# A change to a kernel

A Trainium2 kernel in Tile. Each change is traced through the code before it is run; then its result is given, and at the end why.

## The inputs

From the reference program:

~~~python
D_MODEL = 1024
BATCH = 1
SEQ = 512
DEPTH = 2
N_META = 16
POOL_WIDTH = D_MODEL // 2
POOL_WINDOWS = (2, 4, 8, 16)
POOL_GROUPS = len(POOL_WINDOWS)
POOL_GROUP_DIM = POOL_WIDTH // POOL_GROUPS
N_HEADS = 8
QK_NOPE_DIM = 64
QK_ROPE_DIM = 32
QK_HEAD_DIM = QK_NOPE_DIM + QK_ROPE_DIM
V_HEAD_DIM = 64
MLA_WIDTH = N_HEADS * V_HEAD_DIM
KV_LORA_RANK = 256
Q_LORA_RANK = 768
ROPE_THETA = 10000.0
NORM_EPS = 1e-6
Q_BLOCK = 128
MASK_VALUE = -1e30
IN_SPLITS = (POOL_WIDTH, POOL_WIDTH, Q_LORA_RANK, KV_LORA_RANK, QK_ROPE_DIM, MLA_WIDTH, D_MODEL, D_MODEL)
D_IN = sum(IN_SPLITS)
IN_SPLIT_POINTS = tuple(int(v) for v in np.cumsum(IN_SPLITS)[:-1])
kernel_name = "hybrid_pool_mla_gated_trunk"
_drawn_inputs = setup_inputs
def setup_inputs(seed: int = 0) -> dict:
    key = jax.random.key(seed)
    ks = jax.random.split(key, 18)
    f32 = jnp.float32
    def nrm(k, shape, scale):
        return jax.random.normal(k, shape, f32) * scale
    def gain(k, shape):
        return 1.0 + 0.02 * jax.random.normal(k, shape, f32)
    x = jax.random.normal(ks[0], (BATCH, SEQ, D_MODEL), f32)
    offset = jax.random.randint(ks[1], (BATCH, 1), 0, 4096, dtype=jnp.int32)
    positions = offset + jnp.arange(SEQ, dtype=jnp.int32)[None, :]
    return {
        "x": x,
        "positions": positions,
        "meta_tokens": nrm(ks[2], (N_META, D_MODEL), 1.0),
        "norm_gain": gain(ks[3], (DEPTH, D_MODEL)),
        "w_in": nrm(ks[4], (DEPTH, D_MODEL, D_IN), D_MODEL ** -0.5),
        "pool_w_group": nrm(ks[5], (DEPTH, POOL_GROUPS, POOL_GROUP_DIM, POOL_GROUP_DIM), POOL_GROUP_DIM ** -0.5),
        "pool_scale": gain(ks[6], (DEPTH, POOL_WIDTH)),
        "pool_w_up": nrm(ks[7], (DEPTH, POOL_WIDTH, D_MODEL), POOL_WIDTH ** -0.5),
        "q_a_norm_gain": gain(ks[8], (DEPTH, Q_LORA_RANK)),
        "kv_a_norm_gain": gain(ks[9], (DEPTH, KV_LORA_RANK)),
        "w_q_b": nrm(ks[10], (DEPTH, Q_LORA_RANK, N_HEADS * QK_HEAD_DIM), Q_LORA_RANK ** -0.5),
        "w_kv_b": nrm(ks[11], (DEPTH, KV_LORA_RANK, N_HEADS * (QK_NOPE_DIM + V_HEAD_DIM)), KV_LORA_RANK ** -0.5),
        "q_norm_gain": gain(ks[12], (DEPTH, QK_HEAD_DIM)),
        "k_norm_gain": gain(ks[13], (DEPTH, QK_HEAD_DIM)),
        "mla_w_up": nrm(ks[14], (DEPTH, MLA_WIDTH, D_MODEL), MLA_WIDTH ** -0.5),
        "w_out": nrm(ks[15], (DEPTH, D_MODEL, D_MODEL), (D_MODEL * 2 * DEPTH) ** -0.5),
    }
def setup_inputs(seed=0):
    import zlib
    import numpy as np
    out = dict(_drawn_inputs(seed))
    spreads = {}
    factors = {'meta_tokens': 3.559,
     'norm_gain': 8.0,
     'pool_scale': 8.0,
     'q_a_norm_gain': 8.0,
     'kv_a_norm_gain': 8.0,
     'q_norm_gain': 8.0,
     'k_norm_gain': 8.0}
    for name, (base, spread) in spreads.items():
        noise = np.random.default_rng([zlib.crc32(name.encode()), seed]).standard_normal(out[name].shape)
        drawn = base * np.exp(spread * noise) if base else spread * noise
        out[name] = __import__('jax').numpy.asarray(drawn.astype(out[name].dtype))
    for name, factor in factors.items():
        out[name] = (out[name] * factor).astype(out[name].dtype)
    return out
~~~

## The kernel

This version passes the check below. Parts that the changes do not touch are left out, as marked.

~~~python
import math
from contextlib import ExitStack
import numpy as np
import concourse.bass as bass
import concourse.tile as tile
from concourse import mybir
from concourse._compat import with_exitstack
F32 = mybir.dt.float32
F32R = mybir.dt.float32r
BF16 = mybir.dt.bfloat16
I32 = mybir.dt.int32
AF = mybir.ActivationFunctionType
ALU = mybir.AluOpType
AX = mybir.AxisListType
AP = bass.AP
P = 128
DEPTH = 2
D = 1024
SEQ = 512
NM = 16
T = SEQ + NM
HALF = T // 2
W = 528
WU = 544
H = 8
QK = 96
EPS = 1e-6
NEG = -1e30
TWO_PI = 2.0 * math.pi
SWAP = [i ^ 16 for i in range(32)]
MAGIC = float(1.5 * 2.0 ** 23)
MT_CKV = 0
MT_U = 2
MT_ZP = 6
MT_CQ = 10
MT_GP = 16
MT_ZM = 24
MT_GM = 28
C_ID, C_MASK = 0, 128
C_IK, C_IR = 256, 272
C_KPE, C_CQ = 284, 292
C_MM, C_VBD, C_INVF, C_CNT = 300, 316, 324, 325
N_CONST = 389
G_H, G_CKV, G_CQ, G_QN, G_QR, G_KN, G_KR, G_PS = 0, 8, 10, 16, 17, 18, 19, 20
N_GAIN = 24
FILL = (2950.0, 2850.0)
RESERVE = ("gm5", "gm5")
LAG = 2000.0
SPL = 240
RET = 12500.0
WARM = 8
def cut(v, bits):
    m, e = math.frexp(v)
    return math.ldexp(math.floor(math.ldexp(m, bits)), e - bits)
PI_A = cut(TWO_PI, 10)
PI_B = cut(TWO_PI - PI_A, 10)
PI_C = float(np.float32(TWO_PI - PI_A - PI_B))
@with_exitstack
def trunk(ctx, tc, xT, xrow, mrow, pos, win, wkr, wqb, wkb, wvb, wgr, wpu, wmu, wout, gains, const, yT):
    nc = tc.nc
    pe, act, dve, gp, sp = nc.tensor, nc.scalar, nc.vector, nc.gpsimd, nc.sync
    cp = ctx.enter_context(tc.tile_pool(name="cp", bufs=1))
    sl = ctx.enter_context(tc.tile_pool(name="sl", bufs=1))
    wp = ctx.enter_context(tc.tile_pool(name="wp", bufs=2))
    tp = ctx.enter_context(tc.tile_pool(name="tp", bufs=2))
    sm = ctx.enter_context(tc.tile_pool(name="sm", bufs=1))
    dp = ctx.enter_context(tc.tile_pool(name="dp", bufs=1, space=bass.MemoryType.DRAM))
    pp = ctx.enter_context(tc.tile_pool(name="pp", bufs=1, space=bass.MemoryType.PSUM))
    uid = [0]
    def nm(s):
        uid[0] += 1
        return f"{s}_{uid[0]}"
    def slot(tag, dt=F32, bufs=1, w=W):
        return sl.tile([P, w], dt, tag=tag, name=nm(tag), bufs=bufs)
    def tmp(w=W):
        return tp.tile([P, w], F32, tag="tmp", name=nm("tmp"), bufs=3)
    def sqt():
        return tp.tile([P, HALF], F32, tag="sq", name=nm("sq"), bufs=14)
    def mmt():
        return pp.tile([P, 512], F32, tag="mm", name=nm("mm"), bufs=4)
    def sct():
        return pp.tile([P, 512], F32, tag="S", name=nm("S"), bufs=3)
    FULL = [(0, HALF), (HALF, T)]
    XTOK = [(NM, T)]
    cst = cp.tile([P, N_CONST], F32, name="cst")
    gn = cp.tile([P, DEPTH * N_GAIN], F32, name="gn")
    xb = cp.tile([P, 8, W], F32, name="xb")
    early = []
    def fetch(src, n, raw, eng):
        eng.dma_start(raw[:, :n], src)
        return raw
    def rawt():
        return wp.tile([P, 512], F32, tag="raw", name=nm("raw"), bufs=3)
    early.append(slot("rinv"))
    act.dma_start(early[0][:, 0:512], win[0, MT_CKV, :, 0:512])
    first = sp.dma_start(gn, gains)
    sp.dma_start(xb[:, 0, :T], xT[:, 0, :])
    early.append(fetch(win[0, MT_CKV + 1, :, 0:512], 512, rawt(), sp))
    sp.dma_start(xb[:, 1, :T], xT[:, 1, :])
    xt = [xb[:, k] for k in range(8)]
    warm = cp.tile([P, 1], F32, name="warm")
    gp.memset(warm, 0.0)
    act.activation(warm, warm, AF.Copy)
    posb = slot("u3", I32)
    ident = cst[:, C_ID:C_ID + P]
    ones = cp.tile([P, P], F32, name="ones")
    dve.memset(ones, 1.0)
    wps = pp.tile([P, 512], F32, tag="o", name="wps", bufs=1)
    for i in range(WARM):
        pe.matmul(wps[:, 0:P], ones, ones, start=True, stop=True)
    maskw = cp.tile([P, 512], BF16, name="maskw")
    gp.memset(maskw[:, :512 - P], 0.0)
    identr = cp.tile([P, P], F32R, name="identr")
    def other_loads(made):
        for k in range(2, 8):
            behind(sp.dma_start(xb[:, k, :T], xT[:, k, :]), made)
            if k in (3, 4):
                raw = rawt()
                behind(sp.dma_start(raw, win[0, MT_CKV + k - 3, :, 512:1024]), made)
                early.append(raw)
        behind(sp.dma_start(cst, const), made)
        behind(sp.dma_start(posb[:, :T], pos.partition_broadcast(P)), made)
        dve.tensor_copy(maskw[:, 512 - P:], cst[:, C_MASK:C_MASK + P])
        dve.tensor_copy(identr, ident)
    tcos = cp.tile([P, T], F32, name="tcos")
    tsin = cp.tile([P, T], F32, name="tsin")
    qhl = [[cp.tile([P, T], F32R, name=f"qhl{i}{j}") for j in range(2)] for i in range(2)]
    for j in range(2):
        gp.memset(qhl[0][j][96:128, :].bitcast(F32), 0.0)
        gp.memset(qhl[1][j][32:64, :].bitcast(F32), 0.0)
    vt = cp.tile([P, 4, H, P], F32R, name="vt")
    class Gemm:
        def __init__(self, name, src, width, evac=None, xs=None, segs=None, body=None):
            self.name, self.src, self.width, self.alloc = name, src, width, mmt
            self.evac, self.xs, self.segs, self.body = evac, xs, segs, body
            self.spare = False
    loads = [0]
    def wload(src, n, spare):
        raw = early.pop(0) if early else fetch(src, n, rawt(), sp)
        loads[0] += 1
        pool, th, tl, nb = (tp, "th", "tl", 2) if loads[0] <= 2 or spare else (wp, "whi", "wlo", 3)
        hi = pool.tile([P, W if pool is tp else 512], F32R, tag=th, name=nm("whi"), bufs=nb)
        lo = pool.tile([P, W if pool is tp else 512], F32R, tag=tl, name=nm("wlo"), bufs=nb)
        act.activation(hi[:, :n], raw[:, :n], AF.Copy)
        dve.tensor_sub(lo[:, :n], raw[:, :n], hi[:, :n].bitcast(F32))
        return hi, lo
    def mm3(out, wh, wl, xh, xl, start, stop):
        pe.matmul(out, wh, xh, start=start, stop=False)
        pe.matmul(out, wh, xl, start=False, stop=False)
        newest[0] = pe.matmul(out, wl, xh, start=False, stop=stop)
    newest = [None]
    plan = []
    done = set()
    def stream():
        flat = [(g_, c) for g_ in plan for c in range(0, g_.width, 512)]
        flat[1], flat[2] = flat[2], flat[1]
        def load(i):
            g_, c = flat[i]
            n = min(512, g_.width - c)
            return wload(g_.src[:, c:c + n], n, g_.spare)
        ahead = []
        for i in range(4):
            ahead.append(load(i))
            yield 0.0
        for i, (g_, c) in enumerate(flat):
# ... lines 166 to 171 left out
            else:
                xs = g_.xs()
                K = len(xs)
# ... lines 175 to 194 left out
    def step():
        c = next(main, None)
        if c is None:
            flush()
            return False
        clk[0] += c
        while pend and pend[0][0] <= clk[0]:
            pend.pop(0)[1]()
        return True
    def after(ns, fn):
        pend.append((clk[0] + ns, fn))
        pend.sort(key=lambda e: e[0])
    def flush():
        while pend:
            pend.pop(0)[1]()
    def upto(name):
        while name not in done:
            if not step():
                break
    due = [None]
    def fill(ns, limit):
        if due[0] is None:
            due[0] = clk[0]
        due[0] += ns
        while clk[0] < due[0] and limit not in done and step():
            pass
    def fill_now(ns):
        end = clk[0] + ns
        while clk[0] < end and step():
            pass
    def split(hi, lo, src, a, b):
        act.activation(hi[:, a:b], src, AF.Copy)
        return dve.tensor_sub(lo[:, a:b], src, hi[:, a:b].bitcast(F32))
    def follow(ins, other):
        tc.add_manual_dep(ins.ins, other.ins.name,
                          mybir.DependencyInfo(mybir.DependencyClass.NoSync, mybir.DependencyReason.SCHED_ONLY))
    def behind(ins, other):
        tc.add_manual_dep(ins.ins, other.ins.name,
                          mybir.DependencyInfo(mybir.DependencyClass.Sync, mybir.DependencyReason.DATA))
    def newton(y, a, t):
        dve.tensor_single_scalar(y.bitcast(I32), a.bitcast(I32), 1, op=ALU.logical_shift_right)
        dve.tensor_scalar(y.bitcast(I32), y.bitcast(I32), -1.0, float(0x5F3759DF), op0=ALU.mult, op1=ALU.add)
        dve.tensor_scalar(a, a, -0.5, None, op0=ALU.mult)
        for _ in range(3):
            dve.tensor_mul(t, y, y)
            dve.tensor_mul(t, t, a)
            dve.scalar_tensor_tensor(out=y, in0=t, scalar=1.5, in1=y, op0=ALU.add, op1=ALU.mult)
# ... lines 242 to 254 left out
    scr = dp.tile([P, 8, SEQ], F32, name="scr")
    nsr = [dp.tile([4, T], F32, name=f"nsr{l}") for l in range(DEPTH)]
    ndr = [dp.tile([3, T], F32, name=f"ndr{l}") for l in range(DEPTH)]
    ksr = [dp.tile([H, T], F32, name=f"ksr{l}") for l in range(DEPTH)]
    kdr = [dp.tile([H, T], F32, name=f"kdr{l}") for l in range(DEPTH)]
    hbuf = [(slot(f"hh{k}", F32R), slot(f"hl{k}", F32R)) for k in range(8)]
    class Layer:
# ... lines 262 to 275 left out
        def g(self, c):
            return gn[:, self.l * N_GAIN + c:self.l * N_GAIN + c + 1]
        def split_h(self, k):
            gk, x = self.g(G_H + k), self.xt[k]
            hh, hl = self.hs[k]
            for a, b in FULL if (self.l, k) == (0, 0) else [(0, T)]:
                made = act.activation(hh[:, a:b], x[:, a:b], AF.Copy, scale=gk)
                self.made[k] = self.made[k] or made
                dve.scalar_tensor_tensor(out=hl[:, a:b], in0=x[:, a:b], scalar=gk, in1=hh[:, a:b].bitcast(F32),
                                         op0=ALU.mult, op1=ALU.subtract)
        def square_x(self, k):
            self.xsq[k] = slot(f"cq{4 + k}" if k < 4 else f"q{k}")
            made = act.activation(self.xsq[k][:, :T], self.xt[k][:, :T], AF.Square)
            for w in (1, 2):
                if k % (2 * w) == 2 * w - 1:
                    d, e = self.xsq[k - 2 * w + 1], self.xsq[k + 1 - w]
                    gp.tensor_add(d[:, :T], d[:, :T], e[:, :T])
        def row_sums(self):
            sx = sm.tile([P, 2, 5], F32, tag="sx", name=nm("sx"))
# ... lines 295 to 314 left out
        def norm_sums(self):
# ... lines 316 to 329 left out
            for k in range(0, len(runs), 2):
                for s, (a, b) in enumerate(FULL):
                    for ps, t, m, start, stop in runs[k:k + 2]:
                        g = 64 * s + 32 * (m % 2)
                        mm = pe.matmul(ps[g:g + 32, :HALF], ones[:, 0:32], t[:, a:b], start=start, stop=stop,
                                       tile_position=(0, g))
                        if t is not self.csq[1]:
                            behind(mm, self.csq_last)
            self.kr_sums()
            sums = tmp()
            for s, (a, b) in enumerate(FULL):
                if self.l:
                    act.activation(sums[0:64, a:b], px[64 * s:64 * s + 64, :HALF], AF.Copy)
                dve.tensor_copy(sums[64:128, a:b], pc[64 * s:64 * s + 64, :HALF])
            raw, norms = nsr[self.l], ndr[self.l]
            if self.l:
                sp.dma_start(raw, sums[0:97:32, 0:T])
            else:
                sp.dma_start(raw[2:4], sums[64:97:32, 0:T])
                for _ in rows:
                    pass
            C = T // 16
            parts = lambda d: d.rearrange("i (s c) -> s i c", c=C)
            fill_now(2600)
            nq = sm.tile([16, 4, C], F32, tag="nq", name=nm("nq"))
            na, nt, ny = (sm.tile([16, n, C], F32, tag=t, name=nm(t)) for t, n in (("na2", 2), ("nt2", 2), ("ny2", 3)))
            sp.dma_start(nq, parts(raw))
            dve.tensor_scalar(na[:, 0, :], nq[:, 0, :], 1.0 / D, EPS, op0=ALU.mult, op1=ALU.add)
            dve.scalar_tensor_tensor(out=na[:, 0, :], in0=nq[:, 1, :], scalar=1.0 / D, in1=na[:, 0, :],
                                     op0=ALU.mult, op1=ALU.add)
            dve.tensor_scalar(na[:, 1, :], na[:, 0, :], EPS, None, op0=ALU.mult)
            dve.tensor_scalar(ny[:, 2, :], na[:, 1, :], EPS, None, op0=ALU.mult)
            for m in range(2):
                dve.scalar_tensor_tensor(out=na[:, 1, :], in0=nq[:, 2 + m, :], scalar=1.0 / 256,
                                         in1=na[:, 1, :], op0=ALU.mult, op1=ALU.add)
            newton(ny[:, 0:2, :], na, nt)
            sp.dma_start(parts(norms), ny)
            self.inv, self.cinv = slot("rinv"), slot("q1")
            fill_now(RET / 2)
# ... lines 369 to 371 left out
            for i, d in enumerate((self.inv, self.cinv)):
                behind(sp.dma_start(d[:, 0:T], norms[i:i + 1, :].partition_broadcast(P)), newest[0])
            self.st = [sct(), sct()]
        def columns(self, i):
            c = sm.tile([P, 5], F32, tag=f"col{i}", name=nm("col"))
            row = ndr[self.l][i]
            behind(sp.dma_start(c[:, 0:4], row[NM:T].rearrange("(j p) -> p j", p=P)), newest[0])
            behind(sp.dma_start(c[:, 4:5], row[0:NM].rearrange("(a m b) -> a m b", a=1, b=1).to_broadcast([8, NM, 1])), newest[0])
            return c
        def ev_ckv(self, m):
            def ev(ps, a, b):
                if a == 0:
                    self.cs[m] = (slot("kh", F32R, bufs=2), slot("kl", F32R, bufs=2))
                    self.csq[m] = slot(f"q{2 * m}")
                ch, cl = self.cs[m]
                gc = self.g(G_CKV + m)
                act.activation(ch[:, a:b], ps, AF.Copy, scale=gc)
                dve.scalar_tensor_tensor(out=cl[:, a:b], in0=ps, scalar=gc, in1=ch[:, a:b].bitcast(F32),
                                         op0=ALU.mult, op1=ALU.subtract)
                self.csq_last = act.activation(self.csq[m][:, a:b], ps, AF.Square)
            return ev
        def kr_load(self):
            self.wk = slot("kn3")
            behind(sp.dma_start(self.wk[:, 0:256], wkr[self.l]), newest[0])
            v = self.wk[:, 0:256].rearrange("p (k m) -> p k m", k=8)
            g = gn[:, self.l * N_GAIN + G_H:self.l * N_GAIN + G_H + 8]
            gp.tensor_mul(v, v, g.unsqueeze(2).to_broadcast([P, 8, 32]))
        def kr_sums(self):
            self.kp = slot("kp")
            for a, b in FULL:
                ps = sct()
                for k in range(8):
                    g = 32 * (k % 4)
                    mm = pe.matmul(ps[g:g + 32, :b - a], self.wk[:, 32 * k:32 * k + 32], self.xt[k][:, a:b],
                                   start=k < 4, stop=k >= 4, tile_position=(0, g))
                    behind(mm, self.csq_last)
                t = self.kp[:, a:b]
                act.activation(t, ps[:, :b - a], AF.Copy)
                for g in (32, 64, 96):
                    dve.tensor_add(t[0:32, :], ps[g:g + 32, :b - a], t[0:32, :])
        def kr_rest(self, a, b):
            if a == 0:
                self.kraw = slot("kn3")
            t, kr = self.kp[:, a:b], self.kraw[:, a:b]
            behind(dve.tensor_mul(t, t, self.inv[:, a:b]), newest[0])
            gp.tensor_copy(t[64:96, :], t[0:32, :])
            q = sqt()
            made = act.activation(q[:, :b - a], t, AF.Square)
            self.stat(q[:, :b - a], a, b, C_KPE, made)
            act.activation(kr, t, AF.Copy, scale=self.g(G_KR))
            self.rope(t, kr, a, b)
        def stat(self, q, a, b, c, made):
            for s, (fa, fb) in enumerate(FULL):
                a0, b0 = max(a, fa), min(b, fb)
                if a0 < b0:
                    self.sq.append((s, a0 - fa, b0 - fa, q[:, a0 - a:b0 - a], c, made))
        def stat_go(self, members):
            batch, self.sq = self.sq, []
            count = [0, 0]
            assert len(batch) == 2 * members
            for k, (s, a, b, q, c, made) in enumerate(batch):
                n = count[s]
                count[s] += 1
                g = 32 * s + 64 * (n % 2)
                cuts = [(a, b, g)] if n < members - 1 else [(a, HALF // 2, g), (HALF // 2, b, g + 64)]
                for a0, b0, g in cuts:
                    mm = pe.matmul(self.st[s][g:g + H, a0:b0], cst[:, c:c + H], q[:, a0 - a:b0 - a], start=n < 2,
                                   stop=n == members - 1, tile_position=(0, g))
                    behind(mm, batch[-1][5])
        def stat_rows(self, x0):
            t = tmp()
            for s, (a, b) in enumerate(FULL):
                a = max(a, x0)
                g, o_ = 32 * s, HALF * s
                act.activation(t[0:H, a:b], self.st[s][g:g + H, a - o_:b - o_], AF.Copy)
                dve.tensor_add(t[0:H, a:b], self.st[s][g + 64:g + 64 + H, a - o_:b - o_], t[0:H, a:b])
            return t
        def k_sums(self):
            self.stat_go(5)
            sp.dma_start(ksr[self.l], self.stat_rows(0)[0:H, 0:T])
        def k_factors(self):
            flat = lambda d: d.rearrange("h (s c) -> (h s) c", c=T // 16)
            na, ny, nt = (sm.tile([P, T // 16], F32, tag=t, name=nm(t)) for t in ("ka", "ky", "kt"))
            sp.dma_start(na, flat(ksr[self.l]))
            behind(dve.tensor_scalar(na, na, 1.0 / QK, EPS, op0=ALU.mult, op1=ALU.add), newest[0])
            newton(ny, na, nt)
            sp.dma_start(flat(kdr[self.l]), ny)
            self.bcs = {}
            for h in range(2):
                self.spread_k(h)
        def rope(self, out, src, a, b):
            n = b - a
            t = tmp()
            dve.stream_shuffle(t[:, :n], src, SWAP)
            dve.tensor_mul(t[:, :n], t[:, :n], tsin[:, a:b])
            gp.tensor_mul(src, src, tcos[:, a:b])
            gp.tensor_add(out, src, t[:, :n])
        def ev_u(self, m):
            def ev(ps, a, b):
                if a == 0:
                    self.us[m] = slot(f"u{m}", w=WU)
                    if not self.last:
                        gp.memset(self.us[m][:, 0:NM], 0.0)
                dve.tensor_mul(self.us[m][:, NM + a:NM + b], ps, self.inv[:, a:b])
            return ev
        def ev_silu(self, dst, tag, m):
            def ev(ps, a, b):
                if a == self.x0:
                    dst[m] = slot(f"{tag}{m}") if tag == "u" else xb[:, m]
                d = dst[m][:, a:b]
                t = tmp()
                dve.scalar_tensor_tensor(out=d, in0=ps, scalar=0.5, in1=self.inv[:, a:b],
                                         op0=ALU.mult, op1=ALU.mult)
                act.activation(t[:, :b - a], d, AF.Tanh)
                dve.scalar_tensor_tensor(out=d, in0=t[:, :b - a], scalar=1.0, in1=d, op0=ALU.add, op1=ALU.mult)
            return ev
        def window(self, m):
            s = self.us[m]
            for e in range(m + 1):
                w = 1 << e
                if e < m:
                    a, n, v = 2 * w if not self.last else NM + 2 * w - 1, tmp(WU), 0
                else:
                    a, n, v = NM + self.x0, slot(f"q{m}") if m > 1 else tmp(), NM
                gp.tensor_tensor(out=n[:, a - v:WU - v], in0=s[:, a:WU], in1=s[:, a - w:WU - w], op=ALU.add)
                s = n
            return s
        def mix(self, m, s):
            u, x0 = self.us[m], self.x0
            f = tmp()
            dve.scalar_tensor_tensor(out=f[:, x0:T], in0=s[:, x0:T], scalar=1.0 / (2 << m),
                                     in1=u[:, NM + x0:WU], op0=ALU.mult, op1=ALU.subtract)
            if not self.last:
                dve.tensor_mul(f[:, 0:NM], s[:, 0:NM], cst[:, C_CNT + NM * m:C_CNT + NM * (m + 1)])
                dve.tensor_sub(f[:, 0:NM], f[:, 0:NM], u[:, NM:2 * NM])
            t = "tl" if m % 2 else "th"
            self.ys[m] = (slot(f"u{m}", F32R), tp.tile([P, W], F32R, tag=t, name=nm(t), bufs=2))
            split(*self.ys[m], f[:, x0:T], x0, T)
        def ev_y(self, m):
            def ev(ps, a, b):
                t = tmp()
                dve.scalar_tensor_tensor(out=t[:, :b - a], in0=ps, scalar=self.g(G_PS + m),
                                         in1=self.zps[m][:, a:b], op0=ALU.mult, op1=ALU.mult)
                split(*self.ys[m], t[:, :b - a], a, b)
            return ev
        def ev_cq(self, m):
            def ev(ps, a, b):
                if a == self.x0:
                    self.cqs[m] = (slot(f"cq{2 * m}", F32R), slot(f"cq{2 * m + 1}", F32R))
                ch, cl = self.cqs[m]
                gc = self.g(G_CQ + m)
                act.activation(ch[:, a:b], ps, AF.Copy, scale=gc)
                dve.scalar_tensor_tensor(out=cl[:, a:b], in0=ps, scalar=gc, in1=ch[:, a:b].bitcast(F32),
                                         op0=ALU.mult, op1=ALU.subtract)
                sc = math.sqrt(P / 768.0)
                if m == 0:
                    if a == self.x0:
                        self.acc = slot("racc")
                    act.activation(self.acc[:, a:b], ps, AF.Square, scale=sc)
                    return
                t = tmp()
                act.activation(t[:, :b - a], ps, AF.Square, scale=sc)
                self.acc_last = gp.tensor_add(self.acc[:, a:b], self.acc[:, a:b], t[:, :b - a])
            return ev
        def ev_pu(self, m):
            def ev(ps, a, b):
                if a == self.x0:
                    self.am[m] = xb[:, m]
                act.activation(self.am[m][:, a:b], ps, AF.Copy)
            return ev
        def ev_gp(self, m):
            def ev(ps, a, b):
                t = tmp()
                dve.tensor_mul(t[:, :b - a], ps, self.inv[:, a:b])
                act.activation(t[:, :b - a], t[:, :b - a], AF.Tanh, scale=0.5)
                dve.scalar_tensor_tensor(out=self.am[m][:, a:b], in0=t[:, :b - a], scalar=1.0,
                                         in1=self.am[m][:, a:b], op0=ALU.add, op1=ALU.mult)
            return ev
        def ev_k(self, p):
            def ev(ps, a, b):
                if a == 0:
                    self.kn[p] = slot(f"kn{p}")
                k = self.kn[p][:, a:b]
                dve.tensor_mul(k, ps, self.cinv[:, a:b])
                q = sqt()
                made = act.activation(q[:, :b - a], k, AF.Square)
                act.activation(k, k, AF.Copy, scale=self.g(G_KN))
                self.stat(q[:, :b - a], a, b, C_IK + 7 - 2 * p, made)
                if p == 3 and b == T:
                    after(LAG, self.k_sums)
            return ev
        def v_body(self, k, w):
# ... lines 564 to 567 left out
            self.vb = sm.tile([96, 512], F32R, tag="vb", name=nm("vb"))
            for j in range(4):
                ps = mmt()
                for k in range(2):
                    ch, cl = (t[:, NM + P * j:NM + P * (j + 1)] for t in cs[k])
# ... lines 573 to 575 left out
                pv = ps.rearrange("p (a b) -> p a b", a=H)
                act.activation(hi, pv, AF.Copy, scale=ci)
                dve.scalar_tensor_tensor(out=lo, in0=pv, scalar=ci, in1=hi.bitcast(F32),
                                         op0=ALU.mult, op1=ALU.subtract)
                yield 6 * 216
            ps = mmt()
            for k in range(2):
                r = slot("pa", F32R, bufs=2, w=416)[:, 0:4 * NM].rearrange("p (a b) -> p a b", a=4)
                for i, t in enumerate(cs[k]):
                    dve.tensor_copy(r[:, 2 * i:2 * i + 2, :],
                                    t[:, 0:NM].bitcast(F32).unsqueeze(1).to_broadcast([P, 2, NM]))
                r = r.rearrange("p a b -> p (a b)")
                pe.matmul(ps[0:64], r, wv[k][0], start=k == 0, stop=k == 1)
                newest[0] = pe.matmul(ps[0:32], r[:, 0:32], wv[k][1], start=False, stop=k == 1, skip_group_check=True)
            vf, t = tmp(), tmp()
            act.activation(t[0:32, :512], ps[32:64, :], AF.Copy)
            dve.tensor_add(t[0:32, :512], ps[0:32, :], t[0:32, :512])
            for e in range(2):
                v4 = [x[0:32, :512].rearrange("p (a e b) -> p a e b", a=4, e=2)[:, :, e, :] for x in (vf, t)]
                dve.tensor_scalar(v4[0], v4[1], self.ninv[0:32, 4:5], cst[0:32, C_VBD + e:C_VBD + e + 1],
                                  op0=ALU.mult, op1=ALU.mult)
            act.activation(self.vb[0:32, :], vf[0:32, :512], AF.Copy)
            dve.tensor_sub(self.vb[64:96, :], vf[0:32, :512], self.vb[0:32, :].bitcast(F32))
            act.activation(self.vb[32:64, :], vf[0:32, :512], AF.Copy)
            yield 6 * 216
        def q_stat(self, ps, a, b, c):
            for a0, b0 in FULL:
                a0, b0 = max(a, a0), min(b, b0)
                if a0 < b0:
                    q = sqt()
                    made = act.activation(q[:, :b0 - a0], ps[:, a0 - a:b0 - a], AF.Square)
                    self.stat(q[:, :b0 - a0], a0, b0, c, made)
        def ev_qr(self, r):
            def ev(ps, a, b):
                if a == self.x0:
                    self.qr[r] = (slot(f"q{4 + 2 * r}", F32R), slot(f"q{5 + 2 * r}", F32R))
                    self.qf[r] = slot(f"q{2 + r}")
                f = self.qf[r]
                act.activation(f[:, a:b], ps, AF.Copy, scale=self.g(G_QR))
                self.q_stat(ps, a, b, C_IR + 4 - 4 * r)
                self.rope(f[:, a:b], f[:, a:b], a, b)
                split(*self.qr[r], f[:, a:b], a, b)
            return ev
        def ev_qn(self, p):
            def ev(ps, a, b):
                if a == self.x0:
                    self.qn[p] = slot(f"q{p}")
                act.activation(self.qn[p][:, a:b], ps, AF.Copy, scale=self.g(G_QN))
                self.q_stat(ps, a, b, C_IK + 7 - 2 * p)
            return ev
        def qk_stats(self):
            fill_now(LAG + 100)
            self.stat_go(7)
            sts = self.stat_rows(self.x0)
            if self.last:
                dve.memset(sts[0:H, 0:NM], 1.0)
            fill_now(2600)
            stp = mmt()
            for j in range(4):
                pe.transpose(stp[:, H * j:H * j + H], sts[0:H, NM + P * j:NM + P * (j + 1)], ident[0:H, 0:H])
            pe.transpose(stp[0:NM, 4 * H:5 * H], sts[0:H, 0:NM], ident[0:H, 0:H])
            na, ny, nt = (sm.tile([P, 5, H], F32, tag=t, name=nm(t)) for t in ("na", "ny", "nt"))
            dve.memset(na[:, 4, :], 1.0)
            eps = self.eps.unsqueeze(2).to_broadcast([P, 5, H])
            for r, j, k in ((P, 0, 4), (NM, 4, 5)):
                dve.scalar_tensor_tensor(out=na[0:r, j:k, :], in0=stp[0:r, H * j:H * k].rearrange("p (a b) -> p a b", b=H),
                                         scalar=1.0 / QK, in1=eps[0:r, j:k, :], op0=ALU.mult, op1=ALU.add)
            newton(ny, na, nt)
            self.nqs = sm.tile([P, 5, H], F32, tag="nqs", name=nm("nqs"))
            dve.tensor_scalar(self.nqs, ny, -1.0 / math.sqrt(QK), None, op0=ALU.mult)
            fill_now(9500)
            if not self.last:
                self.smeta = sm.tile([NM, 8, NM], F32, tag="smeta", name=nm("smeta"))
        def spread_k(self, h):
            self.bcs[h] = bc = slot("bc", bufs=3)
            sp.dma_start(bc, kdr[self.l][h:h + 1, :].partition_broadcast(P))
        def prep(self, h):
            p, odd = h // 2, h % 2
            n0, r0 = (64, 0) if odd else (0, 64)
            kf = tmp()
            bc = self.bcs.pop(h)
            if h + 2 < H:
                self.spread_k(h + 2)
            made = [dve.tensor_mul(kf[n0:n0 + 64, :], self.kn[p][n0:n0 + 64, :], bc[n0:n0 + 64, :]),
                    gp.tensor_mul(kf[r0:r0 + 64, :], self.kp[r0:r0 + 64, :], bc[r0:r0 + 64, :])]
            kh, kl = slot("kh", F32R, bufs=2), slot("kl", F32R, bufs=2)
            split(kh, kl, kf[:, :T], 0, T)
            qh, ql = qhl[odd]
            x0 = self.x0
            src = self.qn[p][n0:n0 + 64, x0:T]
            made.append(act.activation(qh[n0:n0 + 64, x0:T], src, AF.Copy))
            if h == 0:
                for ins in made:
                    behind(ins, newest[0])
            dve.tensor_sub(ql[n0:n0 + 64, x0:T], src, qh[n0:n0 + 64, x0:T].bitcast(F32))
            g0 = 32 * (h % 4)
            for d, f in zip((qh, ql), self.qr[h // 4]):
                sp.dma_start(d[r0:r0 + 32, x0:T].bitcast(F32), f[g0:g0 + 32, x0:T].bitcast(F32))
            return kh, kl, qh, ql
        def head(self, h, kq, prev):
# ... lines 676 to 681 left out
            bia = sm.tile([P, 5], F32, tag="bia", name=nm("bia"), bufs=2)
            rs = sm.tile([P, 5], F32, tag="rs", name=nm("rs"), bufs=2)
            def scores(i, out, a, b):
                q0 = NM + P * i
                mm3(out, qh[:, q0:q0 + P], ql[:, q0:q0 + P], kh[:, a:b], kl[:, a:b], True, True)
            def top(i, c, sv, mask):
                dve.tensor_tensor_reduce(out=sv, in0=sv, in1=mask, scale=nqs[:, i, h:h + 1], scalar=3e38,
                                         op0=ALU.add, op1=ALU.min, accum_out=bia[:, c:c + 1])
            def causal(n):
                return maskw[:, 512 - n:]
            def expo(i, c, sv, pv):
                act.activation(pv, sv, AF.Exp, scale=-1.0, bias=bia[:, i:i + 1], accum_out=rs[:, c:c + 1])
# ... lines 694 to 703 left out
            if not self.last:
                mm3(sb[0:NM, 400:416], qh[:, 0:NM], ql[:, 0:NM], kh[:, 0:NM], kl[:, 0:NM], True, True)
                dve.tensor_add(self.smeta[:, h, :], sb[0:NM, 400:416], cst[0:NM, C_MM:C_MM + NM])
            top(2, 2, s2, causal(400))
            expo(1, 1, s1, pt[1])
# ... lines 709 to 719 left out
            else:
                q0 = slice(NM, NM + P)
                self.pv(prev, 1, [lambda k=k, q=q, x=x: pe.matmul(s0, q[:, q0], x[:, 0:144], start=k == 0, stop=k == 2)
                                  for k, (q, x) in enumerate(((qh, kh), (qh, kl), (ql, kh)))])
            top(3, 3, s4, causal(T - SPL))
# ... lines 725 to 731 left out
            if odd == 0:
                self.pm = sm.tile([P, 4, 32], F32, tag="pm", name=nm("pm"), bufs=2)
            for i in range(4):
                n = pt[i].shape[1]
                gp.tensor_mul(self.pm[:, i, 16 * odd:16 * odd + 16], pt[i][:, 0:NM],
                              rs[:, i:i + 1].to_broadcast([P, NM]))
                gp.tensor_mul(pt[i][:, NM:], pt[i][:, NM:], rs[:, i:i + 1].to_broadcast([P, n - NM]))
            return h, pt, self.pm
        def pv(self, prev, part, hosts=()):
# ... lines 741 to 745 left out
            if part == 0:
                self.o = sct() if final else pp.tile([P, 512], F32, tag="o", name=nm("o"), bufs=1)
                if odd == 1:
                    self.pmr = sm.tile([P, 4, 2, 32], F32R, tag="pmr", name=nm("pmr"))
                    act.activation(self.pmr[:, :, 0, :], pm, AF.Copy)
                    dve.tensor_sub(self.pmr[:, :, 1, :], pm, self.pmr[:, :, 0, :].bitcast(F32))
            ops = self.o
            def turned(js):
                tr, c = mmt(), 0
                for j in js:
                    for i in range(j, 4):
                        pe.transpose(tr[:, c:c + P], pt[i][:, NM + P * j:NM + P * (j + 1)], ident)
                        c += P
                th = tp.tile([P, W], F32R, tag="th", name=nm("th"), bufs=2)
                tl = tp.tile([P, W], F32R, tag="tl", name=nm("tl"), bufs=2)
                return th, tl, split(th, tl, tr[:, :c], 0, c)
            def ready(t, fn):
                ins = fn()
                behind(ins, t[2])
                return ins
            def both(j, t, c):
                n = SEQ - P * j
                return pe.matmul(ops[:, P * j:512], vt[:, j, h, :], t[0][:, c:c + n], start=j == 0, stop=j == 3)
            def low(j, t, c, a=0, b=512):
                a, b = max(a, P * j), min(b, 512)
                return pe.matmul(ops[0:64, a:b], vt[:, j, h, 0:64], t[1][:, c + a - P * j:c + b - P * j],
                                 start=False, stop=j == 3, skip_group_check=True)
            def chain(*fns):
                last = None
                for fn in fns:
                    ins = fn()
                    if last is not None:
                        follow(ins, last)
                    last = ins
            if part == 0:
                self.t01 = [turned((0,)), turned((1,))]
            if part == (0 if final else 1):
# ... lines 783 to 791 left out
                if odd == 1:
                    tr = sct() if final else mmt()
                    for i in range(4):
                        pe.matmul(tr[0:64, P * i:P * (i + 1)], self.pmr[:, i].rearrange("p a b -> p (a b)"), identr,
                                  start=True, stop=True)
                    self.mt = slot("racc", F32R)
                    act.activation(self.mt[0:64, 0:512], tr[0:64, :], AF.Copy)
                    act.activation(self.mt[64:96, 0:512], tr[0:32, :], AF.Copy)
            if part < 2:
                return
            t = turned((2, 3))
            chain(lambda: both(2, t, 0), lambda: ready(t, lambda: both(3, t, 256)), lambda: low(3, t, 256), lambda: low(2, t, 0))
            if odd == 0:
                self.op = tmp()
            n0, m0 = (64, 0) if odd else (0, 64)
            op = self.op[n0:n0 + 64, NM:T]
            act.activation(op, ops[m0:m0 + 64, :], AF.Copy)
            dve.tensor_add(op, ops[n0:n0 + 64, :], op)
            if odd == 1:
                op = self.op
                mt = self.mt
                def part2():
                    th, m = mt, mmt()
                    pe.matmul(m, self.vb[:, P * p:P * (p + 1)], th[0:96, 0:512], start=True, stop=True)
                    self.ogs[p] = (slot(f"q{p}", F32R), slot(f"kn{p}", F32R))
                    f = op[:, NM:T]
                    dve.tensor_add(f, m, f)
                    dve.tensor_mul(f, f, self.zms[p][:, NM:T])
                    split(*self.ogs[p], f, NM, T)
                after((3 if p == 3 else 2) * LAG, part2)
        def meta_queries(self):
            smeta = self.smeta
            mxm = sm.tile([NM, 8], F32, tag="mxm", name=nm("mxm"))
            bc = lambda t: t.unsqueeze(2).to_broadcast([NM, 8, NM])
            dve.tensor_mul(smeta, smeta, bc(self.nqs[0:NM, 4, :]))
            dve.tensor_reduce(out=mxm, in_=smeta, axis=AX.X, op=ALU.min)
            dve.tensor_sub(smeta, smeta, bc(mxm))
            act.activation(smeta, smeta, AF.Exp, scale=-1.0)
            dve.tensor_reduce(out=mxm, in_=smeta, axis=AX.X, op=ALU.add)
            dve.reciprocal(mxm, mxm)
            dve.tensor_mul(smeta, smeta, bc(mxm))
            tr = mmt()
            pe.transpose(tr[:, 0:NM], smeta.rearrange("p a b -> p (a b)"), ident[0:NM, 0:NM])
            mh = sm.tile([96, 4 * NM], F32R, tag="mh", name=nm("mh"))
            for p in range(4):
                r, c = slice(32 * p, 32 * p + 32), slice(NM * p, NM * p + NM)
                act.activation(mh[0:32, c], tr[r, 0:NM], AF.Copy)
                act.activation(mh[64:96, c], tr[r, 0:NM], AF.Copy)
                dve.tensor_sub(mh[32:64, c], tr[r, 0:NM], mh[0:32, c].bitcast(F32))
            self.mo = sm.tile([P, 4 * NM], F32, tag="mo", name=nm("mo"))
            def rest():
                mo = mmt()
                for p in range(4):
                    pe.matmul(mo[:, NM * p:NM * (p + 1)], self.vb[:, P * p:P * (p + 1)], mh[:, NM * p:NM * (p + 1)],
                              start=True, stop=True)
                dve.tensor_copy(self.mo, mo[:, 0:4 * NM])
            after(2 * LAG, rest)
        def meta_out(self, p):
            f = tmp()
            dve.tensor_mul(f[:, 0:NM], self.mo[:, NM * p:NM * (p + 1)], self.zms[p][:, 0:NM])
            split(*self.ogs[p], f[:, 0:NM], 0, NM)
        def ev_gm(self, m):
            def ev(ps, a, b):
                if a == self.x0:
                    self.gms[m] = slot(f"cq{m}")
                d = self.gms[m][:, a:b]
                dve.tensor_mul(d, ps, self.inv[:, a:b])
                act.activation(d, d, AF.Tanh, scale=0.5)
            return ev
        def ev_mu(self, m):
            def ev(ps, a, b):
                if a == self.x0:
                    self.mg[m] = self.hs[m]
                t = tmp()
                dve.scalar_tensor_tensor(out=t[:, :b - a], in0=self.gms[m][:, a:b], scalar=1.0, in1=ps,
                                         op0=ALU.add, op1=ALU.mult)
                gp.tensor_add(t[:, :b - a], t[:, :b - a], self.am[m][:, a:b])
                split(*self.mg[m], t[:, :b - a], a, b)
            return ev
        def ev_o(self, m, nxt):
            def ev(ps, a, b):
                xr = tmp()
                if self.last:
                    sp.dma_start(xr[:, a:b], scr[:, m, a - NM:b - NM])
                    xn = xr
                else:
                    sp.dma_start(xr[:, a:b], xT[:, m, a:b])
                    nxt.xt[m] = xb[:, m]
                    xn = nxt.xt[m]
                dve.scalar_tensor_tensor(out=xn[:, a:b], in0=ps, scalar=0.5, in1=xr[:, a:b],
                                         op0=ALU.mult, op1=ALU.add)
                a0 = max(a, NM)
                if self.last:
                    sp.dma_start(yT[:, m, a - NM:b - NM], xn[:, a:b])
                    return
                sp.dma_start(scr[:, m, a0 - NM:b - NM], xn[:, a0:b])
                if b == T:
                    nxt.square_x(m)
            return ev
        def register(self, nxt):
            l, XS = self.l, self.XS
            wi = lambda t: win[l, t]
            hs, ys, cs = (lambda: self.hs), (lambda: self.ys), (lambda: self.cs)
            def add(name, src, width, **kw):
                plan.append(Gemm((l, name), src, width, **kw))
            for m in range(2):
                if (l, m) == (0, 1):
                    plan[-1].alloc = sct
                add(f"ckv{m}", wi(MT_CKV + m), D, evac=self.ev_ckv(m), xs=hs, segs=FULL)
            def cq(m):
                add(f"cq{m}", wi(MT_CQ + m), D, evac=self.ev_cq(m), xs=hs, segs=XS)
            def kk(p):
                add(f"k{p}", wkb[l, p], 256, evac=self.ev_k(p), xs=cs, segs=FULL)
# ... lines 905 to 909 left out
            def zp(m):
                add(f"zp{m}", wi(MT_ZP + m), D, evac=self.ev_silu(self.zps, "xa", m), xs=hs, segs=XS)
            def y(m):
                add(f"y{m}", wgr[l, m], P, evac=self.ev_y(m), xs=lambda: [self.ys[m]], segs=XS)
# ... lines 914 to 931 left out
            for m in range(8):
                add(f"gp{m}", wi(MT_GP + m), D, evac=self.ev_gp(m), xs=hs, segs=XS)
            for m in range(8):
                add(f"gm{m}", wi(MT_GM + m), D, evac=self.ev_gm(m), xs=hs, segs=XS)
# ... lines 936 to 944 left out
        def gap(self):
            fill(FILL[self.l], (self.l, RESERVE[self.l]))
# ... lines 947 to 1039 left out
def arrange(x, positions, meta_tokens, norm_gain, w_in, pool_w_group, pool_scale, pool_w_up, q_a_norm_gain,
            kv_a_norm_gain, w_q_b, w_kv_b, q_norm_gain, k_norm_gain, mla_w_up, w_out):
    ca = np.ascontiguousarray
    def tiles(w, m=P):
        L, K, N = w.shape
        return ca(w.reshape(L, K // P, P, N // m, m).transpose(0, 3, 2, 1, 4).reshape(L, N // m, P, K // P * m))
# ... lines 1046 to 1068 left out
def kernel(**inputs):
# ... lines 1070 to 1073 left out
    args = [nc.dram_tensor(k, a.shape, mybir.dt.from_np(a.dtype), kind="ExternalInput").ap()
            for k, a in arrays.items()]
    y = nc.dram_tensor("yT", (P, 8, SEQ), F32, kind="ExternalOutput").ap()
# ... lines 1077 to 1082 left out
~~~

## The check

Each version is built for the chip and then run in the instruction-level simulator with its race detector on. The run must end, and the outputs must be finite and agree with the reference within bounds. A version can fail by a data race, a semaphore race, a deadlock, NaN or inf, wrong values, a read of memory that it has not written, or a refusal by the build. The simulator fills memory that was never written with NaN and refuses most reads of bytes that still belong to an earlier tile. Tile gives a tile its slot at its first write; tiles of one tag take their slots in the order in which the code first writes them, while other ready work may be reordered; a deadlock over slots is found when the kernel is built.

## Change 1, to the kernel above

~~~diff
--- before.py
+++ after.py
@@ -630,22 +630,24 @@
             if self.last:
                 dve.memset(sts[0:H, 0:NM], 1.0)
             fill_now(2600)
-            stp = mmt()
-            for j in range(4):
-                pe.transpose(stp[:, H * j:H * j + H], sts[0:H, NM + P * j:NM + P * (j + 1)], ident[0:H, 0:H])
-            pe.transpose(stp[0:NM, 4 * H:5 * H], sts[0:H, 0:NM], ident[0:H, 0:H])
+            stp = tmp(WU)
+            dve.transpose(stp[0:32, 0:512], sts[0:32, NM:T])
+            dve.transpose(stp[0:32, 512:544], sts[0:32, 0:32])
             na, ny, nt = (sm.tile([P, 5, H], F32, tag=t, name=nm(t)) for t in ("na", "ny", "nt"))
             dve.memset(na[:, 4, :], 1.0)
-            eps = self.eps.unsqueeze(2).to_broadcast([P, 5, H])
-            for r, j, k in ((P, 0, 4), (NM, 4, 5)):
-                dve.scalar_tensor_tensor(out=na[0:r, j:k, :], in0=stp[0:r, H * j:H * k].rearrange("p (a b) -> p a b", b=H),
-                                         scalar=1.0 / QK, in1=eps[0:r, j:k, :], op0=ALU.mult, op1=ALU.add)
+            v = stp[0:32, 0:512].rearrange("p (j c r) -> p j c r", j=4, c=4)
+            for c in range(4):
+                dve.tensor_scalar(na[32 * c:32 * c + 32, 0:4, :], v[:, :, c, 0:H], 1.0 / QK, None, op0=ALU.mult)
+            dve.tensor_scalar(na[0:NM, 4, :], stp[0:NM, 512:512 + H], 1.0 / QK, None, op0=ALU.mult)
+            dve.tensor_add(na, na, self.eps.unsqueeze(2).to_broadcast([P, 5, H]))
             newton(ny, na, nt)
             self.nqs = sm.tile([P, 5, H], F32, tag="nqs", name=nm("nqs"))
             dve.tensor_scalar(self.nqs, ny, -1.0 / math.sqrt(QK), None, op0=ALU.mult)
             fill_now(9500)
             if not self.last:
-                self.smeta = sm.tile([NM, 8, NM], F32, tag="smeta", name=nm("smeta"))
+                self.smeta32 = sm.tile([32, 8, NM], F32, tag="smeta", name=nm("smeta"))
+                self.smeta = self.smeta32[0:NM]
+                gp.memset(self.smeta32, 0.0)
         def spread_k(self, h):
             self.bcs[h] = bc = slot("bc", bufs=3)
             sp.dma_start(bc, kdr[self.l][h:h + 1, :].partition_broadcast(P))
@@ -830,14 +832,14 @@
             dve.tensor_reduce(out=mxm, in_=smeta, axis=AX.X, op=ALU.add)
             dve.reciprocal(mxm, mxm)
             dve.tensor_mul(smeta, smeta, bc(mxm))
-            tr = mmt()
-            pe.transpose(tr[:, 0:NM], smeta.rearrange("p a b -> p (a b)"), ident[0:NM, 0:NM])
+            tr = sm.tile([32, P], F32, tag="smt", name=nm("smt"))
+            dve.transpose(tr, self.smeta32.rearrange("p a b -> p (a b)"))
+            src = tr.rearrange("p (a b) -> p a b", a=4)[:, :, 0:NM]
             mh = sm.tile([96, 4 * NM], F32R, tag="mh", name=nm("mh"))
-            for p in range(4):
-                r, c = slice(32 * p, 32 * p + 32), slice(NM * p, NM * p + NM)
-                act.activation(mh[0:32, c], tr[r, 0:NM], AF.Copy)
-                act.activation(mh[64:96, c], tr[r, 0:NM], AF.Copy)
-                dve.tensor_sub(mh[32:64, c], tr[r, 0:NM], mh[0:32, c].bitcast(F32))
+            dst = mh.rearrange("p (a b) -> p a b", a=4)
+            act.activation(dst[0:32], src, AF.Copy)
+            act.activation(dst[64:96], src, AF.Copy)
+            dve.tensor_sub(dst[32:64], src, dst[0:32].bitcast(F32))
             self.mo = sm.tile([P, 4 * NM], F32, tag="mo", name=nm("mo"))
             def rest():
                 mo = mmt()
~~~

### Trace

1. The diff, hunk by hunk.
- Hunk 1a (`qk_stats`): `stp` moves from a PSUM tile (tag "mm") to an SBUF tile `tmp(WU)` (tag "tmp", 3 slots, [128, 544] fp32). Five `pe.transpose` calls reading `sts[0:H, ...]` become two `dve.transpose` calls reading `sts[0:32, NM:T]` and `sts[0:32, 0:32]`.
- Hunk 1b: two `scalar_tensor_tensor` calls become four `tensor_scalar` calls into `na[32c:32c+32, 0:4, :]`, one into `na[0:NM, 4, :]`, and one `tensor_add` of `self.eps` over all 128 partitions and 5 columns.
- Hunk 1c: `smeta` grows to `smeta32` [32, 8, 16], set to zero on GpSimd. `self.smeta` is its rows 0:16.
- Hunk 2 (`meta_queries`): `tr` moves from PSUM to an SBUF tile [32, 128] (new tag "smt"), filled by `dve.transpose`. The loop over p becomes three instructions into `dst[0:32]`, `dst[64:96]` and `dst[32:64]`.

2. Who writes `sts`? It is the `t = tmp()` of `stat_rows(self.x0)`. The writes there are `act.activation(t[0:H, a:b], ...)` and `dve.tensor_add(t[0:H, a:b], ...)`, with H = 8. For s = 0 they cover columns max(0, x0):264, and for s = 1 columns 264:528. In the last layer `dve.memset(sts[0:H, 0:NM], 1.0)` fills columns 0:16. Every write under this tile stops at partition 7.

3. What the new transposes read. The first reads `sts[0:32, 16:528]`, which is 32 partitions by 512 columns, or 16 blocks of 32×32. The second reads `sts[0:32, 0:32]`. The old reads were `sts[0:H, ...]` only. Does anything write partitions 8 to 31 between `t = tmp()` and these reads? The diff puts only the memset (rows 0:H) and `fill_now(2600)` there. The fill runs other evacuations, which take their own tiles. So 24 partitions × 528 columns × 4 B are read without a write under this name, in layer 0 and again in layer 1.

4. What those bytes hold. Tag "tmp" has 3 slots, and many tiles pass through it before `qk_stats`. Examples are `sums = tmp()`, the `t` of `rope` (`dve.stream_shuffle(t[:, :n], src, SWAP)`, all 128 partitions), `ev_silu`'s `t[:, :b - a]`, `window`'s `tmp(WU)` and `mix`'s `f[:, x0:T]`. `qk_stats` needs the q statistics, so `kr_rest`, `k_sums` and the `ev_qr` ropes come before it. Whichever slot `sts` gets, its partitions 8 to 31 were last written by earlier tiles. The check refuses most reads of bytes that still belong to an earlier tile, so the first `dve.transpose` of layer 0 is likely stopped. If some bytes had never been written, they would be NaN from unwritten memory, and the read is of the same kind.

5. Would the stale rows reach the result? The Trainium skill, "VectorE: DVE Perf Modes", states that the DVE transpose turns each 32×32 block on its own. So `stp[q, 32b + r] = sts[r, 16 + 32b + q]`. Stale rows r = 8..31 land in columns r = 8..31 of each block. The view `v[:, :, c, 0:H]` takes only r < 8, and `stp[0:NM, 512:520]` does the same. The values never reach `na`, but the refusal is on the read in step 3, so this does not close the fault.

6. Index check of hunk 1b. Here b = 4j + c, and the token is 16 + 128j + 32c + q. It goes to partition 32c + q, column j, head r. The cases:
- c = 0, j = 0, q = 0 gives token 16 on partition 0.
- c = 2, j = 1, q = 5 gives token 213 on partition 69, and the old form gives 16 + 128 + 69 = 213.
- c = 3, j = 3, q = 31 gives token 527 on partition 127.
The meta block is `stp[q, 512 + r] = sts[r, q]` for q < 16, matching the old `stp[0:NM, 4H:5H]`. The layout agrees.

7. Operand legality. Each `tensor_scalar` has one SBUF input starting at partition 0 and an output starting at 0, 32, 64 or 96, 32 partitions wide. No second input is present that could start in another quadrant. `tensor_add(na, na, eps)` has both inputs starting where `na` and `self.eps` start, partition 0 in the old slicing `eps[0:r]`. Both transposes have 32 partitions and a free size of 512, 32 or 128, all multiples of 32, and run SBUF to SBUF in fp32.

8. The wider read of `self.eps`. The old code read `eps[0:16, 4]`, and the new add reads `eps[0:128, 4]`. If `self.eps` comes from `columns`, the printed DMA `c[:, 4:5]` with `to_broadcast([8, NM, 1])` writes 8 × 16 = 128 partitions, which covers the read. The line that assigns `self.eps` is left out. `na[16:128, 4, :]` was set by `dve.memset(na[:, 4, :], 1.0)`, so it becomes 1 plus a small positive number, which `newton` handles finitely.

9. Slots of "tmp". `sts` holds one slot until the two transposes end, and `stp` takes a second. `fill_now(2600)` runs between them while `sts` is alive. That was so before, since the PE transposes also read `sts` after the fill. Any tmp tiles of the fill would have their readers traced before `stp` is first written, so a slot frees up, unless a left-out caller holds two tmp tiles across `qk_stats`. The tag is already sized to 544 columns by `window`'s `tmp(WU)`. `stp` is released after the five `tensor_scalar` reads, all traced before `fill_now(9500)`. The printed lines give no cycle.

10. Space. `smeta32` keeps 8 × 16 × 4 = 512 B per partition. "smt" adds 128 × 4 = 512 B per partition. The total cannot be formed from the printed lines, and the growth is small. Two "mm" allocations go away, which eases PSUM.

11. `smeta32` and hunk 2. `gp.memset(self.smeta32, 0.0)` writes all 32 rows first. `head` then writes `self.smeta[:, h, :]` in the same tile, and Tile orders that write after the memset. The transpose gives `tr[q, 32p + r] = smeta32[r, 32p + q]`, where r is the query and 32p + q = 16h + key. The old `tr[32p + q, r]` held the same value. `src[:, p, 0:16]` goes to `dst[0:32, p, :]`, which is `mh[0:32, 16p:16p+16]`, so the mapping is unchanged. `dve.tensor_sub(dst[32:64], src, dst[0:32])` now has two SBUF inputs, both starting at partition 0, so the same-quadrant rule holds. All of `tr` is written before it is read, and all 96 rows of `mh` are written.

12. Removed waits. The PE transposes and their PSUM reads go, along with the dependencies Tile drew for them. No manual `behind` or `follow` edge was attached to them, and `newest[0]` was not set by them.

13. Weighing. The arithmetic and layouts of both hunks match the old ones, and `smeta32` was padded and zeroed for the 32-row transpose. `sts` got no such fill. The read `sts[0:32, NM:T]` covers partitions 8 to 31 that this tile never wrote, on every schedule, first in layer 0's `qk_stats`. A build refusal over space or a slot deadlock would come earlier, but neither follows from the printed lines. The forecast is a refused read of stale bytes at the first `dve.transpose`.

Verdict before the run: it reads memory that it has not written, or goes out of bounds (chance of passing: 7 in 100).

### Result

The version read memory that it had not written, or went out of bounds.

~~~text
RuntimeError: Attempt to read data for sbuf tensor tmp_406_2225 (id: 353) accessed memory that's potentially conflicting with
  - tmp_341_1867 (line 76, id: 300)
~~~

## Trying a fix

Steps 2 to 4 of the trace found this. The refused tile, `tmp_406_2225`, fits `sts`, whose partitions 8 to 31 `stat_rows` never writes; `tmp_341_1867`, made at line 76, is the earlier tile still owning bytes there. All 32 rows need defined contents before `dve.transpose` reads them.

~~~diff
--- before.py
+++ after.py
@@ -441,4 +441,5 @@
         def stat_rows(self, x0):
             t = tmp()
+            dve.memset(t[0:32, 0:T], 0.0)
             for s, (a, b) in enumerate(FULL):
                 a = max(a, x0)
~~~

The memset is the tile's first write and covers 32 partitions by 528 columns, hence both transposes' reads, in both layers. The copies, adds and last-layer ones overwrite rows 0 to 7 afterwards, so the values stay. No tile or space is added; the slot is claimed slightly earlier, and `k_sums` gets a harmless extra memset. Zero rows land in unused columns. What remains is a hidden fault in the wider read of `self.eps` or in `meta_queries`, which the first run never reached. Chance of passing: 85 in 100.

The patched version passed the check.

The pass confirms that zeroing `t[0:32, 0:T]` lets both transposes read written bytes in the simulator; the patched version was not run on a chip. The patch keeps the whole change, but it only quiets the check: the rows that it zeroes are dropped with or without it, and the values that reach `na` are the same. It costs an extra memset in `k_sums`, which stores only `[0:H, 0:T]`. A tile zeroed in `qk_stats` and passed to `stat_rows` would spare that. No run tested the hunks of the change singly.

## Why change 1 failed

The deciding rule comes from the check: most reads of bytes of a slot that still belong to an earlier tile are refused, that of `dve.transpose` included, even where the values read are later dropped. The original kernel was protected because its `pe.transpose` calls read `sts[0:H, ...]` only, which are the rows that `stat_rows` writes.

Only the checker objects: step 5 shows that no stale row reaches `na`. A chip run: not run.

The trace in hindsight. The forecast was right. Steps 2 to 4 decided it. Step 8 rested on the left-out assignment of `self.eps`, step 9 on left-out callers, and step 10 formed no total. The result settles steps 9 and 10: the version was built, so neither space nor a slot cycle stopped it. The patched version differs only by the memset in `stat_rows`, and its pass bears out step 8 and the layouts of steps 6 and 11 in the simulator. Step 13's "first in layer 0" follows from the code; the message names no layer. Step 7 has two slips that change nothing: the fifth `tensor_scalar` writes `na[0:NM, 4, :]`, which is 16 partitions and not 32, and the change has three `dve.transpose` calls where the step says "Both".

To carry over. When a change widens the read of a tile, as where `dve.transpose` over 32 partitions replaces a PE transpose of 8, check that every byte of the wider read is written under that tile's name before the read, including rows whose results are discarded.
